# A change to a kernel

A Trainium2 kernel in raw Bass. Each change is traced through the code before it is run; then its result is given, and at the end why.

## The inputs

From the reference program:

~~~python
D_MODEL = 1024
BATCH = 1
SEQ = 256
DEPTH = 1
GRID_W = 64
CTX_LEN = 256
HEAD_DIM = 64
A_HEADS = 8
A_KV_HEADS = 2
A_GROUP = A_HEADS // A_KV_HEADS
A_WIDTH = A_HEADS * HEAD_DIM
B_HEADS = 4
B_V_DIM = 2 * HEAD_DIM
B_WIDTH = B_HEADS * B_V_DIM
N_BRANCH = 2
A_Q_COLS = A_HEADS * HEAD_DIM
A_KV_COLS = A_KV_HEADS * HEAD_DIM
B_QK_COLS = B_HEADS * 2 * HEAD_DIM
IN_SPLIT = [A_Q_COLS, A_KV_COLS, A_KV_COLS, B_QK_COLS, B_QK_COLS, B_WIDTH, D_MODEL, D_MODEL]
IN_COLS = sum(IN_SPLIT)
IN_OFFSETS = [int(v) for v in np.cumsum(IN_SPLIT)[:-1]]
ROPE_THETA = 10000.0
AXIS_PAIRS = HEAD_DIM // 4
Q_BLOCK = 128
N_EXPERTS = 32
TOP_K = 4
D_EXPERT = D_MODEL
SWIGLU_LIMIT = 7.0
SWIGLU_ALPHA = 1.702
MOE_BLOCK = 128
N_MOD = 6
EPS = 1e-6
SUBLN_EPS = 1e-5
N_HEADS_SB = 8
N_HEADS_FOX = 8
N_HEADS_MOBA = 8
BRANCH_WIDTH = 8 * HEAD_DIM
N_BRANCH_2 = 3
D_FF = 4 * D_MODEL
MOBA_BLOCK = 256
MOBA_TOPK = 3
MOBA_Q_CHUNK = 32
RMS_EPS = 1e-6
NEG_INF = -1e30
FORGET_BIAS_INIT = 2.0
def setup_inputs(seed=0):
    out = dict(first_inputs(seed))
    for name, value in second_inputs(seed + 1).items():
        if name != "x":
            out[name + "_2"] = value
    return out
def setup_inputs(seed=0):
    import zlib
    import numpy as np
    out = dict(_drawn_inputs(seed))
    spreads = {}
    factors = {'norm_attn': 4.557,
     'q_norm_a': 8.0,
     'k_norm_a': 8.0,
     'q_norm_b': 6.902,
     'k_norm_b': 7.443,
     'lambda_q1': 4.374,
     'lambda_q2': 181.104,
     'lambda_k2': 4.676,
     'subln_b': 3.871,
     'router_b': 3.994,
     'b_gate': 8.0,
     'b_up': 8.0,
     'b_down': 8.0,
     'norm_mix_2': 4.473,
     'norm_mlp_2': 9.299,
     'norm_final_2': 19.997}
    for name, (base, spread) in spreads.items():
        noise = np.random.default_rng([zlib.crc32(name.encode()), seed]).standard_normal(out[name].shape)
        drawn = base * np.exp(spread * noise) if base else spread * noise
        out[name] = __import__('jax').numpy.asarray(drawn.astype(out[name].dtype))
    for name, factor in factors.items():
        out[name] = (out[name] * factor).astype(out[name].dtype)
    return out
~~~

## The kernel

This version passes the check below. Parts that the changes do not touch are left out, as marked.

~~~python
import math
from contextlib import ExitStack
import numpy as np
import concourse.bass as bass
from concourse import mybir
F32 = mybir.dt.float32
I32 = mybir.dt.int32
ALU = mybir.AluOpType
ACT = mybir.ActivationFunctionType
AX = mybir.AxisListType
P = 128
T = 256
TT = T // P
CTX = 256
D = 1024
KC = D // P
HD = 64
A_HEADS, A_KV, B_HEADS = 8, 2, 4
EPS, SUBLN_EPS = 1e-6, 1e-5
# ... lines 20 to 27 left out
RING = 6
CAP = 64
EG = 4
# ... lines 31 to 38 stand in the diff
W_OUT2 = W_BR2 + 3
# ... lines 40 to 42 left out
C_ID, C_SUF, C_STRICT, C_ULE, C_ONES, C_ADDT, C_ZERO, C_CMASK, C_NREL = (
    0, 128, 256, 384, 512, 640, 768, 896, 1024)
C_ROPEC, C_ROPES, C_IOTA, C_ROW0 = 1280, 1408, 1536, 1600
N_CONST = 1601
# ... lines 47 to 49 left out
N_ROW = 552
# ... lines 51 to 75 left out
def two_blocks(nc, t, out):
    ctx = ExitStack()
    with ctx:
# ... lines 79 to 81 left out
        def sem(name):
            if name not in sems:
                sems[name] = ctx.enter_context(nc.semaphore(name))
            return sems[name]
        ring = sb("ring", RING * SLOT)
        const = sb("const", N_CONST)
        vec = sb("vec", N_VEC)
        row = sb("row", N_ROW)
        xres_t = sb("xres", TT * D)
        g_attn = sb("g_attn", D)
        g_moe = sb("g_moe", D)
        rw_t = sb("router_weights", KC * N_EXP)
        wf_t = sb("forget_weights", KC * HEADS2)
# ... lines 95 to 99 left out
        def area(at, words):
            assert at + words <= ARENA
            return arena[:, at:at + words]
        def bank(b, n=512):
            return ps_t[:, 512 * b:512 * b + n]
# ... lines 105 to 109 left out
        ident = cst(C_ID)
        xres = xres_t[:, :].rearrange("p (t d) -> p t d", t=TT)
# ... lines 112 to 121 stand in the diff
        VB = area(11264, 2048).rearrange("p (i c) -> p i c", i=4)
        sig = area(13312, 4096).rearrange("p (s w) -> p s w", s=8)
        xn4 = area(13312, 4096).rearrange("p (i d) -> p i d", i=4)
        ctx_in = area(17408, 2048).rearrange("p (i d) -> p i d", i=2)
        raw = area(17408, 1024).rearrange("p (b w) -> p b w", b=2)
# ... lines 127 to 140 stand in the diff
        sigc = stat[:, 16:32]
# ... lines 142 to 146 left out
        modT = ctx.enter_context(nc.sbuf_tensor("modT", [P, 48, 2], F32))
        scale_a = ctx.enter_context(nc.sbuf_tensor("scale_a", [P, KC, 2], F32))
        scale_m = ctx.enter_context(nc.sbuf_tensor("scale_m", [P, KC], F32))
        nmax = stat[:, 64:96]
        lsum = stat[:, 96:128]
        linv = stat[:, 128:160]
        bss = stat[:, 160:168]
        brs = stat[:, 168:176]
# ... lines 155 to 176 left out
        bias = area(o + 516, 1024)
# ... lines 178 to 202 left out
        block_used = sem("block_used")
        loaded = [sem(f"block_loaded{s}") for s in range(RING)]
# ... lines 205 to 209 left out
        X2["used"] = sem("more_block_used")
        X2["loaded"] = [sem(f"more_block_loaded{i}") for i in range(RING)]
# ... lines 212 to 214 left out
        def weight_block(q, m, last=False):
# ... lines 216 to 220 left out
        def used_count(X, u, q, m, last=False):
            return u * GROUP_BLOCKS + (X["before"] + weight_block(q, m, last) + 2)
        def wq_view(i, cols=512):
            return slot(i)[:, 0:KC * cols].rearrange("p (j n) -> p j n", j=KC)
        def w4_view(i):
            return slot(i).rearrange("p (c n) -> p c n", c=4)
        def ov_passes(e, body, before=None):
# ... lines 228 to 242 left out
        def _(sp_):
            def load(i, dst, src):
                if i >= RING:
                    sp_.wait_ge(block_used, i - RING + 1)
                sp_.dma_start(dst, src).then_inc(loaded[i % RING], 16)
            def load_cols(i, w, c0, cols=512):
                load(i, wq_view(i, cols), w[:, c0:c0 + cols].rearrange("(j p) n -> p j n", p=P))
            def load_rows(i, w):
                load(i, w4_view(i), w.rearrange("(c p) n -> p c n", p=P))
            for i in range(4):
# ... lines 253 to 265 stand in the diff
            def expert_load(X, u, g, q, m, last=False):
                k = weight_block(q, m, last)
                for half in range(2):
                    sp_.wait_ge(X["used"], u * GROUP_BLOCKS + (X["before"] - RING + k + half + 1))
                    i = X["slot"] + k + half
                    src = t[("w_gate", "w_up", "w_down")[m]][bass.ds(g * EG + q, 1), half * 512:half * 512 + 512, :]
                    sp_.dma_start(slot(i), src.rearrange("e (p c) n -> p (e c n)", c=4)
                                  ).then_inc(X["loaded"][i % RING], 16)
# ... lines 274 to 291 left out
            sp_.wait_ge(sem("npass_ready"), 1)
# ... lines 293 to 306 left out
            for tt in range(TT):
                sp_.wait_ge(sem("y_done"), tt + 1)
                sp_.dma_start(out[P * tt:P * tt + P, :], yout[:, tt, :]).then_inc(sem("stored"), 16)
# ... lines 310 to 316 stand in the diff
            def inverse_root(a):
                roots[0] += 1
                pool.wait_ge(sem("mean_ready"), roots[0])
                pool.tensor_tensor(a, a, stat[:, 240:240 + a.shape[1]], ALU.pow).then_inc(sem("root_done"), 1)
# ... lines 321 to 328 stand in the diff
            inverse_root(rstd[:, 0:2])
# ... lines 330 to 335 left out
        def _(act):
            act.dma_start(vec[:, :], t["vec"]).then_inc(sem("vec_in"), 16)
            for i in range(TT):
                act.dma_start(xres[:, i, :], t["x"][P * i:P * i + P, :]).then_inc(sem(f"x_in{i}"), 16)
# ... lines 340 to 349 stand in the diff
                act.wait_ge(sem(f"x_in{i}"), 16)
                src = xres[:, i, :] if i < 2 else ctx_in[:, i - 2, :]
                act.activation(xn4[:, i, :], src, ACT.Square, accum_out=ss[:, i:i + 1]).then_inc(sem("ss_done"), 1)
            def modulation(n):
# ... lines 354 to 360 stand in the diff
            for j in range(0, KC, 2):
                act.wait_ge(sem("ht_tr"), j + 1)
                for m in range(2):
                    last = act.activation(hT[:, j, T * m:T * m + T], bank(4 + j % 4)[:, T * m:T * m + T],
                                          ACT.Identity, scale=scale_a[:, j, m:m + 1], bias=modT[:, j, m:m + 1])
# ... lines 366 to 414 stand in the diff
            def exps(n):
                act.wait_ge(sem("mx_done"), n + 1)
# ... lines 417 to 462 stand in the diff
                              .rearrange("(m e) n -> e m n", m=2)).then_inc(sem("bias_in"), 16)
# ... lines 464 to 468 left out
            for b in range(0, 4, 2):
                act.wait_ge(sem("hm_tr"), b + 1)
                for j in (2 * b, 2 * b + 1):
                    last = act.activation(hmT[:, j, :], bank(4 + b)[:, T * (j % 2):T * (j % 2) + T], ACT.Identity,
                                          scale=scale_m[:, j:j + 1], bias=modT[:, 24 + j, 0:1])
                last.then_inc(sem("hm_act"), 1)
            for i in range(4):
                act.wait_ge(sem("hp_tr"), i + 1)
                act.activation(hperm[:, i // 2, i % 2].rearrange("p c d -> p d c"),
                               bank(4 + i).rearrange("p (d c) -> p d c", c=4), ACT.Copy).then_inc(sem("hp_read"), 1)
            for i in range(TT):
                act.wait_ge(sem("top_done"), i + 1)
                act.activation(eexp[:, i, :], logit[:, i, 0:N_EXP], ACT.Exp,
                               bias=esm[:, i:i + 1]).then_inc(sem("eexp_done"), 1)
            def gather_out(X, it):
                for r in range(4):
                    act.wait_ge(X["gather_done"], it * 4 + (r + 1))
                    act.activation(xeT[:, 2 * r:2 * r + 2, :],
                                   bank(4 + r % 2).rearrange("p (j s) -> p j s", j=2),
                                   ACT.Copy).then_inc(X["gather_read"], 1)
# ... lines 489 to 606 left out
            def exps2(u):
                act.wait_ge(sem("mx2_done"), u + 1)
                for qt in range(2):
                    c0, n = (0, P) if qt == 0 else (P, T)
                    last = act.activation(P2[:, u % 2, c0:c0 + n], P2[:, u % 2, c0:c0 + n], ACT.Exp,
                                          bias=nmax[:, 2 * (u % 4) + qt:2 * (u % 4) + qt + 1],
# ... lines 613 to 648 left out
        def _(dve):
            roots = [0]
            def mean_square(dst, sums, n, eps):
                dve.tensor_scalar(dst, sums, 1.0 / n, eps, ALU.mult, ALU.add).then_inc(sem("mean_ready"), 1)
# ... lines 653 to 655 left out
            def inverse_rms(dst, sums, n, eps):
                mean_square(dst, sums, n, eps)
                root()
# ... lines 659 to 666 left out
            inverse_rms(rstd[:, 0:4], ss[:, 0:4], D, EPS)
            dve.drain()
            for i in range(4):
# ... lines 670 to 676 stand in the diff
                                  row[:, R_LAM + 2 * HD + HD * i:R_LAM + 2 * HD + HD * (i + 1)], ALU.mult)
                dve.drain()
                dve.reduce_sum(lam2[:, i:i + 1], lprod, AX.X)
                dve.drain()
            dve.sem_inc(sem("lam_sums"), 1)
# ... lines 682 to 688 stand in the diff
            dve.drain()
            def add_bias(c0, n):
# ... lines 691 to 694 left out
            dve.scalar_tensor_tensor(scale_a[:, :, :], modT[:, 8:16, :], 1.0,
                                     vec[:, V_NA:V_NA + KC].unsqueeze(2).broadcast_to([P, KC, 2]),
                                     ALU.add, ALU.mult).then_inc(sem("mod_ready"), 1)
            dve.drain()
            for j in range(1, KC, 2):
                dve.wait_ge(sem("ht_tr"), j + 1)
                for m in range(2):
# ... lines 702 to 707 stand in the diff
                    nh, gain, tile = 2, 1, u
                elif u < 8:
# ... lines 710 to 712 left out
                else:
# ... lines 714 to 720 stand in the diff
                b = rt2[:, 0:n].rearrange("p (h d) -> p h d", d=HD)
                dve.reduce_sum(nh_ss[:, 0:nh], sq[:, u % 2, 0:n].rearrange("p (h d) -> p h d", d=HD), AX.X)
# ... lines 723 to 738 left out
                    dve.wait_ge(sem("qkt_done"), u - 1)
# ... lines 740 to 753 stand in the diff
                                     ALU.add, ALU.mult).then_inc(sem("modm_ready"), 1)
            dve.wait_ge(sem("lam_exp"), 1)
# ... lines 756 to 762 stand in the diff
                if k < 16:
                    dve.wait_ge(sem("ex_done"), k + 1)
                    dve.reciprocal(linv[:, k:k + 1], lsum[:, k:k + 1])
                    dve.drain()
                    dve.tensor_scalar(prob[:, k % 4, :], prob[:, k % 4, :], linv[:, k:k + 1], None,
                                      ALU.mult).then_inc(sem("pn_done"), 1)
                else:
                    n = 16 + 2 * (k - 16)
                    dve.wait_ge(sem("ex_done"), n + 2)
                    dve.reciprocal(linv[:, n:n + 2], lsum[:, n:n + 2])
                    dve.drain()
                    dve.tensor_scalar(prob[:, (n + 1) % 4, :], prob[:, (n + 1) % 4, :], linv[:, n + 1:n + 2],
                                      lam, ALU.mult, ALU.mult)
# ... lines 776 to 806 stand in the diff
                m = mergedT[:, 2 * s:2 * s + 2, :].rearrange("p j q -> p (j q)")
                dve.tensor_tensor(m, m, mtmp[:, s % 2, :], ALU.add).then_inc(sem("merged_done"), 1)
            for i, (hh, tt) in enumerate(((0, 0), (0, 1), (1, 0), (1, 1))):
                dve.wait_ge(sem("wo_done"), i + 1)
                cols = slice(512 * hh, 512 * hh + 512)
                dve.tensor_tensor(mtmp[:, i % 2, :], bank(i), g_attn[:, cols], ALU.mult)
                dve.drain()
                dve.tensor_tensor(xres[:, tt, cols], xres[:, tt, cols], mtmp[:, i % 2, :], ALU.add).then_inc(sem("x1_done"), 1)
# ... lines 815 to 886 left out
                dve.tensor_tensor(gbuf, bank(0), bias[:, 0:512], ALU.add).then_inc(X["gate_read"], 1)
# ... lines 888 to 1070 left out
            for i in range(4):
                tt, hh = i // 2, i % 2
# ... lines 1073 to 1083 left out
        def _(pe):
            def ready(i):
                pe.wait_ge(loaded[i % RING], 16 * (i // RING + 1))
            owed = [False]
            def used():
                owed[0] = True
            def tell_used(first):
                if owed[0]:
                    first.then_inc(block_used, 1)
                owed[0] = False
            def product(dst, terms):
                for k, (a, b) in enumerate(terms):
                    last = pe.matmul(dst, a, b, start=k == 0, stop=k == len(terms) - 1)
                    if k == 0 and len(terms) > 1:
                        tell_used(last)
                return last
# ... lines 1100 to 1110 stand in the diff
                used()
# ... lines 1112 to 1125 stand in the diff
            for n in range(4):
                ada(n, W_ADA1 + n)
# ... lines 1128 to 1137 left out
            pe.wait_ge(sem("ht_act"), KC // 2)
# ... lines 1139 to 1229 stand in the diff
                    for kc in range(4):
                        last = pe.transpose(bank(4 + k % 2)[:, P * kc:P * kc + P],
                                            prob[:, n % 4, P * kc:P * kc + P], ident)
                    last.then_inc(sem("pt_done"), 1)
                if 0 <= k - 1 < 16 and (k - 1) % 4 == 3:
# ... lines 1235 to 1257 stand in the diff
                    w = wq_view(first + hh)
# ... lines 1259 to 1283 left out
            for i in range(4):
                tt, half = i // 2, i % 2
# ... lines 1286 to 1407 left out
                      lambda: pe.sem_inc(X2["used"], RING))
# ... lines 1409 to 1416 left out
            def project2(s):
                kind, half = (s // 2) % 3, s % 2
# ... lines 1419 to 1430 left out
                if half:
                    used()
                last.then_inc(sem("proj2_done"), 1)
# ... lines 1434 to 1440 stand in the diff
                    last.then_inc(sem("f_done"), 1)
# ... lines 1442 to 1444 left out
            product(bank(5)[:, 8:16], [(ones, fsm[:, 64:72]), (ule, fsm[:, 72:80])]).then_inc(sem("cq_done"), 1)
# ... lines 1446 to 1579 left out
    row = np.concatenate([a(n)[0] for n in ("q_norm_a", "k_norm_a", "q_norm_b", "k_norm_b", "lambda_q1",
                                            "lambda_q2", "lambda_k1", "lambda_k2", "router_b", "b_forget_2")])
# ... lines 1582 to 1606 left out
~~~

## The check

Each version is built for the chip and then run in the instruction-level simulator with its race detector on. The run must end, and the outputs must be finite and agree with the reference within bounds. A version can fail by a data race, a semaphore race, a deadlock, NaN or inf, wrong values, a read of memory that it has not written, or a refusal by the build. The simulator fills memory that was never written with NaN and refuses most reads of bytes that still belong to an earlier tile.

## Change 1, to the kernel above

~~~diff
--- before.py
+++ after.py
@@ -31,8 +31,9 @@
 GROUPS = N_EXP // EG
 BLK_EXP = 6
 EPAD = N_EXP + EG
-W_ADA1, W_KVA, W_KB, W_VB, W_QA, W_QB, W_GATE = 0, 4, 5, 6, 7, 8, 9
-W_ADA2, W_OA, W_OB, W_OUT, W_MOE = 13, 21, 22, 23, 25
+W_ADA1, W_KVA, W_KB, W_QA, W_QB, W_VB = 0, 4, 7, 9, 11, 15
+W_ADA2 = (5, 6, 8, 10, 12, 13, 14, 16)
+W_GATE, W_OA, W_OB, W_OUT, W_MOE = 17, 21, 22, 23, 25
 W_QKV2 = W_MOE + N_EXP * BLK_EXP
 W_GB2 = W_QKV2 + 9
 W_BR2 = W_GB2 + 6
@@ -112,10 +113,9 @@
         rw = rw_t[:, :].rearrange("p (j e) -> p j e", j=KC)
         wf = wf_t[:, :].rearrange("p (j e) -> p j e", j=KC)
         hT = area(0, 4096).rearrange("p (j q) -> p j q", j=KC)
-        PTA = area(0, 4096).rearrange("p (s k q) -> p s k q", s=4, k=4)
-        PTB = area(0, 2048).rearrange("p (s k q) -> p s k q", s=4, k=4)
-        QA = area(4096, 2048).rearrange("p (h q) -> p h q", h=8)
-        QB = area(6144, 2048).rearrange("p (h q) -> p h q", h=8)
+        QA = area(4096, 1024).rearrange("p (h q) -> p h q", h=4)
+        QB = area(5120, 1024).rearrange("p (h q) -> p h q", h=4)
+        PTH = area(6144, 2048).rearrange("p (s k q) -> p s k q", s=2, k=4)
         KTA = area(8192, 512)
         KTB = area(8704, 2048).rearrange("p (h k) -> p h k", h=4)
         VA = area(10752, 512).rearrange("p (i c) -> p i c", i=4)
@@ -127,14 +127,29 @@
         sq = area(18432, 1024).rearrange("p (b w) -> p b w", b=2)
         prob = area(17408, 2048).rearrange("p (b w) -> p b w", b=4)
         modp = area(19456, 1024).rearrange("p (b w) -> p b w", b=2)
+        modp2 = area(13312, 1024).rearrange("p (b w) -> p b w", b=2)
         rt1, rt2 = area(19456, 512), area(19968, 512)
         hat = area(20480, 1024).rearrange("p (b w) -> p b w", b=2)
         yaT = area(19456, 1024).rearrange("p (c q) -> p c q", c=4)
         ybT = area(20480, 1024).rearrange("p (c q) -> p c q", c=4)
-        onorm = area(4096, 256).rearrange("p (b w) -> p b w", b=2)
-        squares = area(4352, 256).rearrange("p (b w) -> p b w", b=2)
+        obuf = area(4096, 1024).rearrange("p (i w) -> p i w", i=8)
+        squares = area(6144, 1024).rearrange("p (i w) -> p i w", i=8)
         mergedT = area(8704, 2048).rearrange("p (j q) -> p j q", j=KC)
         mtmp = area(4096, 1024).rearrange("p (b w) -> p b w", b=2)
+        def pta(s):
+            return hT[:, 4 * s:4 * s + 4, T:2 * T] if s < 2 else PTH[:, s - 2]
+        def ptb(s):
+            return hT[:, 2 * s:2 * s + 2, T:2 * T].rearrange("p a (b q) -> p a b q", b=2)
+        def first_score(k):
+            return k if k < 16 else 16 + 2 * (k - 16)
+        def gate_fill(k):
+            return 8 + k - 16 if 16 <= k < 24 else k // 2 if k < 16 and k % 2 == 0 else None
+        def ada_step(s):
+            return {4: 4, 6: 5, 8: 6, 10: 7, 12: 8, 13: 9, 14: 10}.get(s)
+        def ada_bank(n):
+            return n % 2 if n < 4 else 6
+        def mod_bank(n):
+            return 2 + n % 2 if n < 4 else 7 if n < 11 else 5
         cs_t = rw_t[:, :].rearrange("p (j m) -> p j m", j=KC)
         ss = stat[:, 0:8]
         rstd = stat[:, 8:16]
@@ -253,13 +268,18 @@
                 load_cols(W_ADA1 + i, t["w_ada"], 512 * i)
             w_in = t["w_in"]
             load_cols(W_KVA, w_in, 512, 256)
-            for i, c0 in ((W_KB, 1280), (W_VB, 1792), (W_QA, 0), (W_QB, 768)):
-                load_cols(i, w_in, c0)
+            first = {W_KB: 1280, W_QA: 0, W_QB: 768, W_VB: 1792}
+            for i in range(W_KVA + 1, W_GATE):
+                if i in W_ADA2:
+                    load_cols(i, t["w_ada"], 2048 + 512 * W_ADA2.index(i))
+                else:
+                    load_cols(i, w_in, first[i])
             for i in range(4):
                 load_cols(W_GATE + i, w_in, 2304 + 512 * i)
-            for i in range(8):
-                load_cols(W_ADA2 + i, t["w_ada"], 2048 + 512 * i)
-            load_rows(W_OA, t["w_oa"])
+            sp_.wait_ge(block_used, W_OA - RING + 1)
+            for g, half_in in ((0, sem("oa_in")), (1, loaded[W_OA % RING])):
+                sp_.dma_start(w4_view(W_OA)[64 * g:64 * g + 64],
+                              t["w_oa"][T * g:T * g + T, :].rearrange("(c p) n -> p c n", c=4)).then_inc(half_in, 16)
             load_rows(W_OB, t["w_ob"])
             for i in range(2):
                 load_cols(W_OUT + i, t["w_out"], 512 * i)
@@ -310,7 +330,6 @@
             sp_.wait_ge(sem("stored"), 16 * TT)
         @block.gpsimd
         def _(pool):
-            pool.memset(area(4096, 4096), 0.0).then_inc(sem("q_zeroed"), 1)
             pool.memset(stat[:, 240:248], -0.5)
             pool.drain()
             roots = [0]
@@ -321,8 +340,7 @@
             inverse_root(rstd[:, 0:4])
             for u in range(12):
                 inverse_root(nh_rs[:, 0:2 if u < 4 else 8])
-            for i in range(8):
-                inverse_root(brs[:, i:i + 1])
+            inverse_root(brs)
             inverse_root(rstd[:, 0:2])
             pool.wait_ge(sem("npass_ready"), 1)
             ov_passes(pool, lambda p: None)
@@ -340,10 +358,10 @@
             for i in range(2):
                 act.dma_start(ctx_in[:, i, :], t["ctx"][P * i:P * i + P, :]).then_inc(sem(f"x_in{2 + i}"), 16)
             act.dma_start(const[:, :], t["const"]).then_inc(sem("const_in"), 16)
-            act.dma_start(row[:, :], t["row"].broadcast_to([P, N_ROW])).then_inc(sem("row_in"), 16)
-            act.dma_start(g_attn[:, :], t["b_ada"][:, 2 * D:3 * D].broadcast_to([P, D])).then_inc(sem("gb_in"), 16)
-            act.dma_start(g_moe[:, :], t["b_ada"][:, 5 * D:6 * D].broadcast_to([P, D])).then_inc(sem("gb_in"), 16)
-            act.dma_start(wf_t[:, :], t["w_forget"]).then_inc(sem("wf_in"), 16)
+            act.dma_start(row[:, :], t["row"].broadcast_to([P, N_ROW])).then_inc(sem("small_in"), 16)
+            act.dma_start(g_attn[:, :], t["b_ada"][:, 2 * D:3 * D].broadcast_to([P, D])).then_inc(sem("small_in"), 16)
+            act.dma_start(g_moe[:, :], t["b_ada"][:, 5 * D:6 * D].broadcast_to([P, D])).then_inc(sem("small_in"), 16)
+            act.dma_start(wf_t[:, :], t["w_forget"]).then_inc(sem("small_in"), 16)
             act.wait_ge(sem("vec_in"), 16)
             act.activation(sigc, vec[:, V_C:V_C + 16], ACT.Sigmoid).then_inc(sem("sigc_done"), 1)
             for i in range(4):
@@ -354,7 +372,8 @@
                 act.wait_ge(sem("ada_done"), n + 1)
                 if n >= 2:
                     act.wait_ge(sem("modt_done"), n - 1)
-                act.activation(modp[:, n % 2, :], bank(n % 2), ACT.Copy).then_inc(sem("modp_done"), 1)
+                act.activation((modp if n < 4 else modp2)[:, n % 2, :], bank(ada_bank(n)),
+                               ACT.Copy).then_inc(sem("modp_done"), 1)
             for n in range(4):
                 modulation(n)
             act.wait_ge(sem("mod_ready"), 1)
@@ -366,49 +385,41 @@
                 last.then_inc(sem("ht_act"), 1)
             def qk_out(u):
                 act.wait_ge(sem("qkt_done"), u + 1)
-                b = bank(4 + u % 4).rearrange("p (c q) -> p c q", c=4)
+                b = bank(4 + u % 2).rearrange("p (c q) -> p c q", c=4)
                 if u < 4:
                     last = act.activation(KTA[:, P * u:P * u + P], b[:, 0, :], ACT.Copy)
                 elif u < 8:
                     last = act.activation(KTB[:, :, P * (u - 4):P * (u - 3)], b, ACT.Copy)
                 elif u < 10:
-                    if u == 8:
-                        act.wait_ge(sem("q_zeroed"), 1)
                     tt = u - 8
                     for g in range(2):
                         for odd in range(2):
                             last = act.activation(
-                                QA[64 * g:64 * g + 64, 4 * g + odd:4 * g + 4:2, P * tt:P * tt + P],
+                                QA[64 * g:64 * g + 64, odd:4:2, P * tt:P * tt + P],
                                 b[64 * odd:64 * odd + 64, 2 * g:2 * g + 2, :], ACT.Copy, scale=HD ** -0.5)
                 else:
                     tt = u - 10
-                    for m in range(2):
-                        last = act.activation(QB[64 * m:64 * m + 64, m:8:2, P * tt:P * tt + P],
-                                              b[64 * m:64 * m + 64, :, :], ACT.Copy, scale=HD ** -0.5)
+                    last = act.activation(QB[:, :, P * tt:P * tt + P], b, ACT.Copy, scale=HD ** -0.5)
                 last.then_inc(sem("qkt_read"), 1)
-            UNIT = [0, 1, 2, 3, 4, 5, 6, 7, None, None, None, None, 8, 9, 10, 11]
-            for s in range(24):
+            for s in range(16):
+                if ada_step(s) is not None:
+                    modulation(ada_step(s))
                 act.wait_ge(sem("proj_done"), s + 1)
                 b = bank(s % 4)
-                if s < 16 and UNIT[s] is not None:
-                    u = UNIT[s]
-                    n = P if u < 4 else 512
-                    if u >= 2:
-                        act.wait_ge(sem("hat_done"), u - 1)
-                    act.activation(raw[:, u % 2, 0:n], b[:, 0:n], ACT.Copy)
-                    last = act.activation(sq[:, u % 2, 0:n], b[:, 0:n], ACT.Square)
-                    if u < 4:
-                        last = act.activation(VA[:, u, :], b[:, P:2 * P], ACT.Copy)
+                if s < 12:
+                    n = P if s < 4 else 512
+                    if s >= 2:
+                        act.wait_ge(sem("hat_done"), s - 1)
+                    act.activation(raw[:, s % 2, 0:n], b[:, 0:n], ACT.Copy)
+                    last = act.activation(sq[:, s % 2, 0:n], b[:, 0:n], ACT.Square)
+                    if s < 4:
+                        last = act.activation(VA[:, s, :], b[:, P:2 * P], ACT.Copy)
                     last.then_inc(sem("proj_read"), 1)
-                elif s < 12:
-                    act.activation(VB[:, s - 8, :], b, ACT.Copy).then_inc(sem("proj_read"), 1)
                 else:
-                    act.activation(sig[:, s - 16, :], b, ACT.Sigmoid).then_inc(sem("proj_read"), 1)
-                if 3 <= s < 19 and UNIT[s - 3] is not None:
-                    qk_out(UNIT[s - 3])
-            act.wait_ge(sem("hat_done"), 12)
-            for n in range(4, 12):
-                modulation(n)
+                    act.activation(VB[:, s - 12, :], b, ACT.Copy).then_inc(sem("proj_read"), 1)
+                if 3 <= s < 15:
+                    qk_out(s - 3)
+            modulation(11)
             act.dma_start(rw_t[:, :], t["router_w"]).then_inc(sem("rw_in"), 16)
             act.wait_ge(sem("lam_sums"), 1)
             act.activation(lam2, lam2, ACT.Exp).then_inc(sem("lam_exp"), 1)
@@ -417,46 +428,54 @@
                 if n >= 4:
                     k = n - 4 if n < 20 else 16 + (n - 20) // 2
                     act.wait_ge(sem("pt_done"), k + 1)
-                act.activation(prob[:, n % 4, :], bank(n % 3), ACT.Exp, bias=nmax[:, n:n + 1],
+                act.activation(prob[:, n % 4, :], bank(n % 4), ACT.Exp, bias=nmax[:, n:n + 1],
                                accum_out=lsum[:, n:n + 1]).then_inc(sem("ex_done"), 1)
             def pt_out(k):
                 act.wait_ge(sem("pt_done"), k + 1)
-                b = bank(4 + k % 2).rearrange("p (k q) -> p k q", k=4)
+                b = bank(4 + k % 2)
                 if k < 16:
-                    c, hh, qt = k // 4, (k // 2) % 2, k % 2
+                    c, qt, g = k // 4, (k // 2) % 2, k % 2
                     if c >= 2:
                         act.wait_ge(sem("pv_done"), c - 1)
-                    dst = PTA[:, 2 * (c % 2) + hh, :, P * qt:P * qt + P]
+                    dst = pta(2 * (c % 2) + g)[:, :, P * qt:P * qt + P]
+                    b = b.rearrange("p (k q) -> p k q", k=4)
                 else:
                     act.wait_ge(sem("pv_done"), max(3, k - 16 + 1))
-                    dst = PTB[:, (k - 16) % 4]
+                    dst = ptb((k - 16) % 4)
+                    b = b.rearrange("p (a b q) -> p a b q", a=2, b=2)
                 act.activation(dst, b, ACT.Copy).then_inc(sem("pt_read"), 1)
             def pv_out(v):
                 act.wait_ge(sem("pv_done"), v + 1)
                 if v < 4:
-                    act.activation(yaT[:, v, :], bank(6 + v % 2, T), ACT.Copy).then_inc(sem("ya_read"), 1)
+                    act.activation(yaT[:, v, :], bank(6, T), ACT.Copy).then_inc(sem("pv_read"), 1)
                 else:
+                    act.activation(obuf[:, v - 4, :], bank(6, P), ACT.Copy).then_inc(sem("pv_read"), 1)
                     act.drain()
-                    act.activation(squares[:, v % 2, :], bank(6 + v % 2, P), ACT.Square,
+                    act.activation(squares[:, v - 4, :], obuf[:, v - 4, :], ACT.Square,
                                    accum_out=bss[:, v - 4:v - 3]).then_inc(sem("bss_done"), 1)
-            def yb_out(i):
-                act.wait_ge(sem("ybt_done"), i + 1)
-                act.activation(ybT[:, i // 2, P * (i % 2):P * (i % 2) + P], bank(3, P), ACT.Copy,
+            exps(0)
+            for k in range(24 + 1):
+                if k + 1 < 24:
+                    exps(first_score(k + 1))
+                if 16 <= k + 1 < 24:
+                    exps(first_score(k + 1) + 1)
+                if k < 24:
+                    pt_out(k)
+                if gate_fill(k) is not None and gate_fill(k) % 2 == 1:
+                    s = gate_fill(k) // 2
+                    act.wait_ge(sem("gate_done"), s + 1)
+                    act.activation(sig[:, s, :], bank(7), ACT.Copy).then_inc(sem("gate_read"), 1)
+                if 0 <= k - 1 < 16 and (k - 1) % 4 == 3:
+                    pv_out((k - 1) // 4)
+                if 16 <= k - 1 < 24:
+                    pv_out(4 + k - 1 - 16)
+            act.drain()
+            for s in range(8):
+                act.activation(sig[:, s, :], sig[:, s, :], ACT.Sigmoid).then_inc(sem("sig_ready"), 1)
+            for half in range(2):
+                act.wait_ge(sem("ybt_done"), half + 1)
+                act.activation(ybT[:, 2 * half:2 * half + 2, :].rearrange("p c q -> p (c q)"), bank(4 + half), ACT.Copy,
                                scale=sub08).then_inc(sem("ybt_read"), 1)
-            for k in range(24 + 4):
-                if k < 16:
-                    exps(k)
-                elif k < 24:
-                    exps(16 + 2 * (k - 16))
-                    exps(17 + 2 * (k - 16))
-                if 0 <= k - 1 < 24:
-                    pt_out(k - 1)
-                if k - 2 >= 3 and (k - 2) < 16 and (k - 2) % 4 == 3:
-                    pv_out((k - 2) // 4)
-                if 16 <= k - 2 < 24:
-                    pv_out(4 + k - 2 - 16)
-                if 16 <= k - 3 < 24:
-                    yb_out(k - 3 - 16)
             for quad in range(4):
                 act.dma_start(btab[32 * quad:32 * quad + 32, :].rearrange("p (m n) -> p m n", m=2),
                               t["b_all"][0:2 * N_EXP, 512 * (quad // 2):512 * (quad // 2) + 512]
@@ -670,7 +689,7 @@
                 dve.wait_ge(sem(f"x_in{i}"), 16)
                 src = xres[:, i, :] if i < 2 else ctx_in[:, i - 2, :]
                 dve.tensor_scalar(xn4[:, i, :], src, rstd[:, i:i + 1], None, ALU.mult).then_inc(sem("xn_done"), 1)
-            dve.wait_ge(sem("row_in"), 16)
+            dve.wait_ge(sem("small_in"), 64)
             lprod = stat[:, 176:176 + 64]
             for i in range(2):
                 dve.tensor_tensor(lprod, row[:, R_LAM + HD * i:R_LAM + HD * (i + 1)],
@@ -682,7 +701,7 @@
             def mod_columns(n):
                 dve.wait_ge(sem("modt_done"), n + 1)
                 dve.tensor_reduce(modT[:, 4 * n:4 * n + 4, :],
-                                  bank(2 + n % 2).rearrange("p (q g m) -> p q g m", q=4, g=4)[:, :, :, 0:2]
+                                  bank(mod_bank(n)).rearrange("p (q g m) -> p q g m", q=4, g=4)[:, :, :, 0:2]
                                   .rearrange("p q g m -> p q m g"), AX.X, ALU.add).then_inc(sem("modt_read"), 1)
             for n in range(4):
                 mod_columns(n)
@@ -702,6 +721,13 @@
                     last = dve.tensor_scalar(hT[:, j, T * m:T * m + T], bank(4 + j % 4)[:, T * m:T * m + T],
                                              scale_a[:, j, m:m + 1], modT[:, j, m:m + 1], ALU.mult, ALU.add)
                 last.then_inc(sem("ht_dve"), 1)
+            def modulation_out(n):
+                if 6 <= n < 10:
+                    mod_columns(n)
+                else:
+                    g = (g_attn if n < 6 else g_moe)[:, 512 * (n % 2):512 * (n % 2) + 512]
+                    dve.wait_ge(sem("modt_done"), n + 1)
+                    dve.tensor_tensor(g, bank(mod_bank(n)), g, ALU.add).then_inc(sem("modt_read"), 1)
             dve.wait_ge(sem("const_in"), 16)
             for u in range(12):
                 if u < 4:
@@ -714,7 +740,7 @@
                     nh, gain, tile = 8, 2, u - 10
                 n = nh * HD
                 dve.drain()
-                dve.wait_ge(sem("proj_read"), (u if u < 8 else u + 4) + 1)
+                dve.wait_ge(sem("proj_read"), u + 1)
                 src = raw[:, u % 2, 0:n].rearrange("p (h d) -> p h d", d=HD)
                 g = row[:, R_GAIN + HD * gain:R_GAIN + HD * (gain + 1)].unsqueeze(1).broadcast_to([P, nh, HD])
                 a = rt1[:, 0:n].rearrange("p (h d) -> p h d", d=HD)
@@ -740,14 +766,10 @@
                 dve.tensor_tensor(hat[:, u % 2, 0:n].rearrange("p (h d) -> p h d", d=HD), a,
                                   nh_rs[:, 0:nh].unsqueeze(2).broadcast_to([P, nh, HD]),
                                   ALU.mult).then_inc(sem("hat_done"), 1)
-            dve.wait_ge(sem("gb_in"), 32)
-            for n in range(4, 12):
-                if 6 <= n < 10:
-                    mod_columns(n)
-                else:
-                    g = (g_attn if n < 6 else g_moe)[:, 512 * (n % 2):512 * (n % 2) + 512]
-                    dve.wait_ge(sem("modt_done"), n + 1)
-                    dve.tensor_tensor(g, bank(2 + n % 2), g, ALU.add).then_inc(sem("modt_read"), 1)
+                if ada_step(u) is not None:
+                    modulation_out(ada_step(u))
+            for n in range(8, 12):
+                modulation_out(n)
             dve.drain()
             add_bias(24, 16)
             dve.scalar_tensor_tensor(scale_m[:, :], modT[:, 32:40, 0], 1.0, vec[:, V_NM:V_NM + KC],
@@ -756,7 +778,7 @@
             dve.scalar_tensor_tensor(lam, lam2[:, 0:1], LAM_INIT, lam2[:, 1:2], ALU.add, ALU.subtract)
             def maxes(n):
                 dve.wait_ge(sem("sc_done"), n + 1)
-                dve.reduce_max(nmax[:, n:n + 1], bank(n % 3), AX.X)
+                dve.reduce_max(nmax[:, n:n + 1], bank(n % 4), AX.X)
                 dve.drain()
                 dve.tensor_scalar(nmax[:, n:n + 1], nmax[:, n:n + 1], -1.0, None, ALU.mult).then_inc(sem("mx_done"), 1)
             def normalise(k):
@@ -776,31 +798,28 @@
                     dve.drain()
                     dve.scalar_tensor_tensor(prob[:, n % 4, :], prob[:, n % 4, :], linv[:, n:n + 1],
                                              prob[:, (n + 1) % 4, :], ALU.mult, ALU.subtract).then_inc(sem("pn_done"), 1)
-            def head_norm(i):
-                dve.wait_ge(sem("bss_done"), i + 1)
-                inverse_rms(brs[:, i:i + 1], bss[:, i:i + 1], P, SUBLN_EPS)
-                dve.drain()
-                if i >= 2:
-                    dve.wait_ge(sem("ybt_done"), i - 1)
-                dve.tensor_scalar(onorm[:, i % 2, :], bank(6 + i % 2, P), brs[:, i:i + 1], None,
-                                  ALU.mult).then_inc(sem("on_done"), 1)
             maxes(0)
-            for k in range(24 + 3):
-                if k + 1 < 16:
-                    maxes(k + 1)
-                elif 16 <= k + 1 < 24:
-                    maxes(16 + 2 * (k + 1 - 16))
-                    maxes(17 + 2 * (k + 1 - 16))
-                if k < 24:
-                    normalise(k)
-                if 16 <= k - 2 < 24:
-                    head_norm(k - 2 - 16)
-            dve.wait_ge(sem("on_done"), 8)
+            def step_maxes(k):
+                maxes(first_score(k))
+                if k >= 16:
+                    maxes(first_score(k) + 1)
+            step_maxes(0)
+            step_maxes(1)
+            for k in range(24):
+                normalise(k)
+                if k + 2 < 24:
+                    step_maxes(k + 2)
+            dve.wait_ge(sem("bss_done"), 8)
+            inverse_rms(brs, bss, P, SUBLN_EPS)
+            dve.drain()
+            dve.tensor_tensor(obuf, obuf, brs.unsqueeze(2).broadcast_to([P, 8, P]), ALU.mult).then_inc(sem("on_done"), 1)
             for s in range(4):
+                dve.wait_ge(sem("sig_ready"), s + 1)
                 dve.wait_ge(sem("ta_done"), s + 1)
                 dve.tensor_tensor(mergedT[:, 2 * s:2 * s + 2, :].rearrange("p j q -> p (j q)"), bank(s),
                                   sig[:, s, :], ALU.mult).then_inc(sem("ta_read"), 1)
             for s in range(4):
+                dve.wait_ge(sem("sig_ready"), s + 5)
                 dve.wait_ge(sem("tb_done"), s + 1)
                 dve.tensor_tensor(mtmp[:, s % 2, :], bank(4 + s), sig[:, 4 + s, :], ALU.mult).then_inc(sem("tb_read"), 1)
                 dve.drain()
@@ -1100,11 +1119,11 @@
             def ada(n, i):
                 ready(i)
                 if n >= 2:
-                    pe.wait_ge(sem("modp_done"), n - 1)
+                    pe.wait_ge(sem("modp_done"), n - 1 if n < 4 else n)
                 w = wq_view(i)
                 for c in range(2):
                     for g in range(4):
-                        last = pe.matmul(bank(n % 2)[32 * g:32 * g + 32, :], cs_t[:, 2 * g + c, :],
+                        last = pe.matmul(bank(ada_bank(n))[32 * g:32 * g + 32, :], cs_t[:, 2 * g + c, :],
                                          w[:, 2 * g + c, :], start=c == 0, stop=c == 1)
                         tell_used(last)
                 last.then_inc(sem("ada_done"), 1)
@@ -1112,14 +1131,14 @@
             def mod_transpose(n):
                 pe.wait_ge(sem("modp_done"), n + 1)
                 if n >= 2:
-                    pe.wait_ge(sem("modt_read"), n - 1)
+                    pe.wait_ge(sem("modt_read"), n - 1 if n < 4 else n)
                 for q in range(4):
-                    last = pe.transpose(bank(2 + n % 2)[:, P * q:P * q + P], modp[:, n % 2, P * q:P * q + P], ident)
+                    last = pe.transpose(bank(mod_bank(n))[:, P * q:P * q + P], (modp if n < 4 else modp2)[:, n % 2, P * q:P * q + P], ident)
                 last.then_inc(sem("modt_done"), 1)
             def mod_rows(n):
                 pe.wait_ge(sem("modp_done"), n + 1)
-                pe.wait_ge(sem("modt_read"), n - 1)
-                pe.matmul(bank(2 + n % 2), const[:, C_ROW0:C_ROW0 + 1].broadcast_to([P, P]), modp[:, n % 2, :],
+                pe.wait_ge(sem("modt_read"), n - 1 if n < 4 else n)
+                pe.matmul(bank(mod_bank(n)), const[:, C_ROW0:C_ROW0 + 1].broadcast_to([P, P]), (modp if n < 4 else modp2)[:, n % 2, :],
                           start=True, stop=True).then_inc(sem("modt_done"), 1)
             pe.wait_ge(sem("cs_done"), 1)
             pe.wait_ge(sem("const_in"), 16)
@@ -1139,91 +1158,91 @@
             pe.wait_ge(sem("ht_dve"), KC // 2)
             def qk_transpose(u):
                 pe.wait_ge(sem("hat_done"), u + 1)
-                if u >= 4:
-                    pe.wait_ge(sem("qkt_read"), u - 3)
+                if u >= 2:
+                    pe.wait_ge(sem("qkt_read"), u - 1)
                 for c in range(1 if u < 4 else 4):
-                    last = pe.transpose(bank(4 + u % 4)[:, P * c:P * c + P], hat[:, u % 2, P * c:P * c + P], ident)
+                    last = pe.transpose(bank(4 + u % 2)[:, P * c:P * c + P], hat[:, u % 2, P * c:P * c + P], ident)
                 last.then_inc(sem("qkt_done"), 1)
             steps = [(W_KVA, 256, i) for i in range(4)] + [(W_KB, 512, i) for i in range(4)]
-            steps += [(W_VB, 512, i) for i in range(4)] + [(W_QA, 512, i) for i in range(2)]
-            steps += [(W_QB, 512, i) for i in range(2)]
-            UNIT = [0, 1, 2, 3, 4, 5, 6, 7, None, None, None, None, 8, 9, 10, 11]
+            steps += [(W_QA, 512, i) for i in range(2)] + [(W_QB, 512, i) for i in range(2)]
+            steps += [(W_VB, 512, i) for i in range(4)]
             pe.wait_ge(sem("modt_read"), 4)
-            for s in range(24):
+            for s in range(16):
+                if ada_step(s) is not None:
+                    ada(ada_step(s), W_ADA2[ada_step(s) - 4])
                 if s >= 4:
                     pe.wait_ge(sem("proj_read"), s - 3)
                 dst = bank(s % 4)
-                if s < 16:
-                    i, cols, tile = steps[s]
-                    ready(i)
-                    w = wq_view(i, cols)
-                    last = product(dst[:, 0:cols], [(hT[:, j, P * tile:P * tile + P], w[:, j, :]) for j in range(KC)])
-                    if s == 15 or steps[s + 1][0] != i:
-                        used()
-                else:
-                    i, part = W_GATE + (s - 16) // 2, (s - 16) % 2
-                    ready(i)
-                    w = wq_view(i)
-                    for c in range(2):
-                        c0 = T * part + P * c
-                        last = product(dst[:, T * c:T * c + T],
-                                       [(w[:, j, c0:c0 + P], hT[:, j, 0:T]) for j in range(KC)])
-                    if part == 1:
-                        used()
+                i, cols, tile = steps[s]
+                ready(i)
+                w = wq_view(i, cols)
+                last = product(dst[:, 0:cols], [(hT[:, j, P * tile:P * tile + P], w[:, j, :]) for j in range(KC)])
+                if s == 15 or steps[s + 1][0] != i:
+                    used()
                 last.then_inc(sem("proj_done"), 1)
-                if 2 <= s < 18 and UNIT[s - 2] is not None:
-                    qk_transpose(UNIT[s - 2])
-            pe.wait_ge(sem("proj_read"), 24)
-            for n in range(4, 12):
-                ada(n, W_ADA2 + n - 4)
-                if n > 4:
-                    (mod_transpose if 6 <= n - 1 < 10 else mod_rows)(n - 1)
+                if ada_step(s) is not None:
+                    (mod_transpose if 6 <= ada_step(s) < 10 else mod_rows)(ada_step(s))
+                if 2 <= s < 14:
+                    qk_transpose(s - 2)
+            def gate_half(h):
+                s, c = h // 2, h % 2
+                i, c0 = W_GATE + s // 2, T * (s % 2) + P * c
+                if c == 0 and s:
+                    pe.wait_ge(sem("gate_read"), s)
+                ready(i)
+                w = wq_view(i)
+                last = product(bank(7)[:, T * c:T * c + T], [(w[:, j, c0:c0 + P], hT[:, j, 0:T]) for j in range(KC)])
+                if h % 4 == 3:
+                    used()
+                if c == 1:
+                    last.then_inc(sem("gate_done"), 1)
+            ada(11, W_ADA2[7])
+            def scores_pair(n):
+                if n >= 4:
+                    pe.wait_ge(sem("ex_done"), n - 2)
+                for r in range(2):
+                    rows = slice(64 * r, 64 * r + 64)
+                    if n < 16:
+                        h, qt = n // 4, (n // 2) % 2
+                        last = pe.matmul(bank((n + r) % 4), QA[rows, h, P * qt:P * qt + P], KTA[rows, :], start=True,
+                                         stop=True)
+                    else:
+                        h, qt = (n - 16) // 4, ((n - 16) // 2) % 2
+                        last = pe.matmul(bank((n + r) % 4), QB[rows, h, P * qt:P * qt + P], KTB[rows, h, :], start=True,
+                                         stop=True)
+                last.then_inc(sem("sc_done"), 2)
+            pe.wait_ge(sem("qkt_read"), 12)
+            pe.wait_ge(sem("proj_read"), 16)
+            for n in (0, 2):
+                scores_pair(n)
+            issued = 4
             mod_rows(11)
-            def scores(n):
-                if n >= 3:
-                    pe.wait_ge(sem("ex_done"), n - 2)
-                if n < 16:
-                    pe.matmul(bank(n % 3), QA[:, n // 2, P * (n % 2):P * (n % 2) + P], KTA, start=True,
-                              stop=True).then_inc(sem("sc_done"), 1)
-                else:
-                    h, qt, m = (n - 16) // 4, ((n - 16) // 2) % 2, n % 2
-                    pe.matmul(bank(n % 3), QB[:, 2 * h + m, P * qt:P * qt + P], KTB[:, h, :], start=True,
-                              stop=True).then_inc(sem("sc_done"), 1)
-            pe.wait_ge(sem("qkt_read"), 12)
-            pe.wait_ge(sem("modp_done"), 12)
-            pe.wait_ge(sem("modt_read"), 12)
-            issued = 0
+            pe.wait_ge(sem("modt_read"), 11)
             def weighted_a(c):
                 pe.wait_ge(sem("pt_read"), 4 * c + 4)
-                if c >= 2:
-                    pe.wait_ge(sem("ya_read"), c - 1)
-                g = c // 2
+                if c:
+                    pe.wait_ge(sem("pv_read"), c)
                 for kc in range(4):
-                    for hh in range(2):
-                        last = pe.matmul(bank(6 + c % 2, T)[64 * hh:64 * hh + 64, :], VA[:, kc, 64 * g:64 * g + 64],
-                                         PTA[:, 2 * (c % 2) + hh, kc, :], start=kc == 0, stop=kc == 3)
+                    for g in range(2):
+                        last = pe.matmul(bank(6, T)[64 * g:64 * g + 64, :], VA[:, kc, 64 * g:64 * g + 64],
+                                         pta(2 * (c % 2) + g)[:, kc, :], start=kc == 0, stop=kc == 3)
                 last.then_inc(sem("pv_done"), 1)
             def weighted_b(i):
                 pe.wait_ge(sem("pt_read"), 16 + i + 1)
-                if i < 2:
-                    pe.wait_ge(sem("ya_read"), 3 + i)
-                else:
-                    pe.wait_ge(sem("on_done"), i - 1)
+                pe.wait_ge(sem("pv_read"), 4 + i)
                 h = i // 2
-                product(bank(6 + i % 2, P), [(PTB[:, i % 4, kc, :], VB[:, kc, P * h:P * h + P])
-                                             for kc in range(4)]).then_inc(sem("pv_done"), 1)
-            def yb_transpose(i):
-                pe.wait_ge(sem("on_done"), i + 1)
-                if i:
-                    pe.wait_ge(sem("ybt_read"), i)
-                pe.transpose(bank(3, P), onorm[:, i % 2, :], ident).then_inc(sem("ybt_done"), 1)
-            for k in range(24 + 3):
-                last_n = k if k < 16 else 17 + 2 * (k - 16)
-                while issued < min(last_n + 3, 32):
-                    scores(issued)
-                    issued += 1
+                pt = ptb(i % 4)
+                product(bank(6, P), [(pt[:, kc // 2, kc % 2, :], VB[:, kc, P * h:P * h + P])
+                                     for kc in range(4)]).then_inc(sem("pv_done"), 1)
+            for k in range(24 + 1):
+                while k + 2 < 24 and issued <= first_score(k + 2):
+                    scores_pair(issued)
+                    issued += 2
+                if gate_fill(k) is not None:
+                    gate_half(gate_fill(k))
                 if k < 24:
                     pe.wait_ge(sem("pn_done"), k + 1)
+                    pe.wait_ge(sem("modt_read"), 12)
                     if k >= 2:
                         pe.wait_ge(sem("pt_read"), k - 1)
                     n = k if k < 16 else 16 + 2 * (k - 16)
@@ -1235,23 +1254,35 @@
                     weighted_a((k - 1) // 4)
                 if 16 <= k - 1 < 24:
                     weighted_b(k - 1 - 16)
-                if 16 <= k - 2 < 24:
-                    yb_transpose(k - 2 - 16)
-            pe.wait_ge(sem("ya_read"), 4)
-            pe.wait_ge(sem("ybt_read"), 8)
+            def branch_product(base, i, src, s, name):
+                w = w4_view(i)
+                for c in range(2):
+                    c0 = T * s + P * c
+                    last = product(bank(base + s)[:, T * c:T * c + T],
+                                   [(w[:, k, c0:c0 + P], src[:, k, :]) for k in range(4)])
+                if s == 3:
+                    used()
+                last.then_inc(sem(name), 1)
+            pe.wait_ge(sem("pv_read"), 4)
             pe.wait_ge(sem("ex_done"), 32)
-            pe.wait_ge(sem("on_done"), 8)
-            for base, i, src, name in ((0, W_OA, yaT, "ta_done"), (4, W_OB, ybT, "tb_done")):
-                ready(i)
-                w = w4_view(i)
-                for s in range(4):
-                    for c in range(2):
-                        c0 = T * s + P * c
-                        last = product(bank(base + s)[:, T * c:T * c + T],
-                                       [(w[:, k, c0:c0 + P], src[:, k, :]) for k in range(4)])
-                    if s == 3:
-                        used()
-                    last.then_inc(sem(name), 1)
+            ready(W_OA)
+            pe.wait_ge(sem("oa_in"), 16)
+            for s in range(2):
+                branch_product(0, W_OA, yaT, s, "ta_done")
+            pe.wait_ge(sem("on_done"), 1)
+            pe.wait_ge(sem("pt_read"), 24)
+            for i in range(8):
+                last = pe.transpose(bank(4 + i // 4)[:, P * (i % 4):P * (i % 4) + P], obuf[:, i, :], ident)
+                if i % 4 == 3:
+                    last.then_inc(sem("ybt_done"), 1)
+            for s in range(2, 4):
+                branch_product(0, W_OA, yaT, s, "ta_done")
+            pe.wait_ge(sem("ybt_read"), 2)
+            pe.wait_ge(sem("pv_read"), 12)
+            pe.wait_ge(sem("gate_read"), 8)
+            ready(W_OB)
+            for s in range(4):
+                branch_product(4, W_OB, ybT, s, "tb_done")
             def out_product(srcT, first, read, done):
                 for hh in range(2):
                     ready(first + hh)
@@ -1434,7 +1465,7 @@
             for s in range(STICK_STEPS):
                 project2(s)
                 if s == 1:
-                    pe.wait_ge(sem("wf_in"), 16)
+                    pe.wait_ge(sem("small_in"), 64)
                     for tt in range(TT):
                         last = product(bank(4)[:, 8 * tt:8 * tt + 8],
                                        [(hT2[:, j, P * tt:P * tt + P], wf[:, j, :]) for j in range(KC)])
~~~

### Trace

1. The hunks in order:
- Block numbers: `W_ADA2` becomes a tuple interleaved with KB, QA, QB, VB; gates are 17–20, OA 21.
- Areas: `QA`, `QB` halve; `PTH`, `obuf`, `modp2` are new; `squares` moves and grows; `pta`/`ptb` reuse columns T:2T of `hT`. Helper index functions are added.
- SP: loads in the new order; `w_oa` in two halves on `oa_in` and `loaded[3]`.
- Pool: the `q_zeroed` memset goes; one `inverse_root(brs)` replaces eight.
- ACT: four DMAs share `small_in`; `modulation` moves into the projection loop; `qk_out` uses banks 4–5; `exps` uses `bank(n % 4)`; gate, `pv_out` and sigmoid code is new.
- DVE: `small_in` wait, `mod_bank`, `modulation_out`, `maxes` on four banks, `step_maxes`, one joint head norm, `sig_ready` waits.
- PE: `ada` on bank 6, `gate_half`, `scores_pair`, new branch products, and the `small_in` wait for `wf`.

2. Ring order. PE finishes with 0–3, 4 (s=3), 5 (s=4), 6 (s=6), 7 (s=7), 8, 9, 10, 11, 12, 13, 14, 15 (s=15), 16 (`ada(11, ...)`). This equals the load order. Block 15 at s=12 needs `block_used >= 10`; by then blocks 0–10 have been told. The load of 21 waits for 16, and the first matmul of `ada(11)` tells block 15, which makes 16. Block 22 needs 17, told by `gate_half(0)`. `ready(W_OA)` asks `loaded[3] >= 64`: blocks 3, 9, 15, 21 give 4×16. Closed.

3. Layout of `w_oa`. Partition 64g+p, chunk c holds row 256g+64c+p. `scores_pair` takes h=n//4 and r, meaning head 4r+h, since `QA[64 * g:64 * g + 64, odd:4:2]` takes chunks 2g and 2g+1. `weighted_a(c)` puts head 4g+c on partitions 64g, rows (4g+c)·64+d. The two agree. `QB` and `KTB` both hold head half m at partitions 64m, and contraction is over 64 rows only, so no zero fill is needed. Removing `q_zeroed` removes its wait too.

4. `small_in`: do four DMAs on one semaphore allow an early pass? Both consumers wait for 64, the full sum, so every transfer has landed. Closed.

5. `ada` in the projection loop. At s=4 `ada(4)` waits `modp_done >= 4`; ACT copies bank 6 into `modp2[:, 0]` after `ada_done >= 5`. `modp2` covers 13312–14336, old `xn4`, whose transposes precede on PE. `mod_rows(4)` waits `modp_done >= 5` and `modt_read >= 4`. At s=6 `mod_rows(5)` needs `modt_read >= 5`, which DVE gives after unit 4. At s=13 `mod_transpose(9)` needs `modt_read >= 9`; DVE reaches n=8 after unit 11, whose inputs are `proj_read >= 12` and `qkt_done >= 10`, the latter given at s=11. No cycle. Bank 5 for n=11 is free after `qkt_read >= 12`. Closed.

6. Score banks. `scores_pair(4)` writes banks 0 and 1 after `ex_done >= 2`, meaning exps 0 and 1. For n=30, `ex_done >= 28` covers exps up to 27, on banks 2 and 3. The row tiles r=0 and r=1 go to different banks, so the row-tile rule in the Trainium skill's PSUM page is met. `last.then_inc(sem("sc_done"), 2)` raises by two; matmuls complete in program order, so both products are finished. One summary line in the skill speaks of compute increments of 1; whether 2 on a matmul is refused is not settled by the printed lines.

7. DVE maxima, by hand. The patched text reads:
`maxes(0)`
`def step_maxes(k): maxes(first_score(k)) ...`
`step_maxes(0)`
`step_maxes(1)`
The line `maxes(0)` is unchanged context and stays. `first_score(0)` is 0, so `maxes(0)` runs twice. Is that harmless? Each call does `dve.reduce_max(nmax[:, n:n + 1], bank(n % 4), AX.X)`, a drain, then the negation with `.then_inc(sem("mx_done"), 1)`.
- First call: nmax[0] = −max, `mx_done` = 1.
- ACT: `exps(0)` waits `mx_done >= 1`, then reads `bank(0)` and `bias=nmax[:, 0:1]`.
- Second call: its only wait is `sc_done >= 1`, already true. It reads bank 0 and overwrites nmax[0] with +max, then with −max.
No wait on `ex_done` or anything from ACT stands before the second write. ACT reads nmax[0] after value 1 while DVE writes it: an unordered write and read of SBUF. Both engines also read PSUM bank 0 on the same quadrants with no order; the PSUM page says even read against read collides there.

8. Does the extra increment shift later counts? After the second call `mx_done` = 2. `exps(1)` waits `mx_done >= 2`, so it passes before `maxes(1)` has written nmax[1]. In general `exps(n)` is admitted once `maxes(n-1)` is done, while DVE writes nmax[n] and reads `bank(n % 4)`. At n=17, k=16, `mx_done` is 18 after `maxes(16)`, the same hole. For n=31 the threshold 32 is met after `maxes(30)`. Every exponential reads its bias unordered with its writer. The total becomes 33; only `exps(n)` is printed as waiting on it. Since all waits are lower bounds, the surplus causes no hang.

9. Could another order close it? `normalise(0)` waits for `ex_done >= 1`, but it comes after `step_maxes(1)`. PE's `sc_done` comes from PE alone: `scores_pair(0)` and `(2)` need nothing from exps. So nothing orders DVE's second pass after `exps(0)`.

10. Remaining places. `sig[0]` over `modp2` is written after `gate_done`, which follows `mod_rows(11)` on PE. `squares` over `PTH` is written after `pv_done >= 5`, past `weighted_a(3)`. `obuf` over `QA` is written when all A scores are done. Gate indices run 0–7 on even k below 16, then 8–15 for k=16–23; `gate_half(2)` waits `gate_read >= 1`, which ACT gives at k=2 after `gate_fill(2)=1`. PE's k=2 wait is `pt_read >= 1`, and ACT reaches that. No deadlock.

11. Weighing. The duplicated `maxes(0)` leaves DVE rewriting `nmax[:, 0:1]` and rereading bank 0 against `exps(0)`, on every schedule unordered, and puts `mx_done` one ahead for all 32 scores. Stale or unwritten biases (wrong values, or a read of memory that it has not written) are possible consequences, but the unordered access is met first and is certain. The forecast is a data race.

Verdict before the run: it fails with a data race (chance of passing: 4 in 100).

### Result

The version produced NaN or inf.

~~~text
NonfiniteError: dt.float32@ps_set:[[4096, 128], [1, 512]]_acted has 61121 nonfinite elements, 93.26324462890625%
~~~

## Trying a fix

Step 7's duplicated `maxes(0)`. The message's 128 by 512 float32 `ps_set` operand fits `bank(0)`, likely read by `exps(0)`: `nmax[:, 0:1]` is +max between the second `reduce_max` and its negation, so Exp overflows; 61121 of 65536 is 93.26%. One call must go.

~~~diff
--- before.py
+++ after.py
@@ -799,5 +799,4 @@
                     dve.scalar_tensor_tensor(prob[:, n % 4, :], prob[:, n % 4, :], linv[:, n:n + 1],
                                              prob[:, (n + 1) % 4, :], ALU.mult, ALU.subtract).then_inc(sem("pn_done"), 1)
-            maxes(0)
             def step_maxes(k):
                 maxes(first_score(k))
~~~

With the old call gone, `step_maxes(0)` writes `nmax[:, 0:1]` once and `mx_done` reaches n+1 only after `maxes(n)`, so all 32 exponentials follow their own maximum. The total is 32. The PE, DVE and ACT loops recount without a cycle: pair n needs `ex_done >= n - 2`, and each maximum is issued in time. The risk is a fault further on, in the gate banks, the reused areas or left-out code, that the overflow hid. Chance of passing: 87 in 100.

The patched version passed the check.

The run confirms that removing the surplus call is enough for the check; the patched version was not run on a chip. It does not confirm which exponential overflowed. `exps(4)` and every fourth one after it read `bank(0)` too. The message prints no start offset, so an exponential on another bank, such as `exps(1)`, is not excluded: released one count early, it can read the +max that `maxes(1)` writes before its negation. "so Exp overflows" also needs scores large enough. The patch cures the fault, adds no wait and gives up nothing of the change. No second printed place has the same slip.

## Why change 1 failed

The wait of `exps(n)` for `mx_done` of at least n + 1 covers the bias only if `mx_done` cannot reach n + 1 before `maxes(n)` has raised it. The surplus increment of the second `maxes(0)` lets `exps(n)` pass while `maxes(n)` is still writing. In the kernel before the change, the same bare call was safe because its loop began at `maxes(k + 1)`.

A chip could give wrong results too (not run): the code's wait no longer covers the bias, and the PSUM page says two engines on one bank and quadrant at the same time collide, reads included.

The trace in hindsight. Steps 7 and 8 reached the real cause, and their counts hold: `exps(1)` waits for 2, `exps(17)` for 18, the total is 33. Step 11 went wrong. It took "the unordered access is met first and is certain" as settled and ranked the values below it. Being unordered does not establish that the race report precedes the value check; the run stopped at nonfinite values.

Step 7 had already written that nmax[0] passes through +max. Following that into `bias=nmax[:, n:n + 1]` gives exp(score + max). The inputs multiply `q_norm_a` and `k_norm_a` by 8.0, which makes large scores and overflow plausible. That chain was visible before the run, though which report comes first is not decided by any printed rule.

Step 6 left the increment of 2 open; the patched version keeps it, so the check accepts it.

To carry over. When a change moves the first trip of a pipelined loop into a prologue, count the increments against the consumer's waits. If one is surplus, work out what value the released consumer reads, intermediate values included, before choosing between a race and NaN or inf.
